# A change to a kernel

A Trainium2 kernel in raw Bass. Each change is traced through the code before it is run; then its result is given, and at the end why.

## The inputs

From the reference program:

~~~python
D_MODEL = 1024
BATCH = 1
SEQ = 256
DEPTH = 2
CONV_CH = D_MODEL // 2
CONV_WIDTH = 31
NSA_HEADS = 8
NSA_KV_HEADS = 2
HEAD_DIM = (D_MODEL // 2) // NSA_HEADS
CMP_BLOCK = 32
CMP_STRIDE = 16
CMP_HIDDEN = 256
SEL_BLOCK = 64
SEL_TOP_N = 16
WINDOW = 512
Q_BLOCK = 128
FORCE_SCORE = 1e4
SHORT_CONV_WIDTH = 3
MEM_LEN = 256
XA_HEADS = 4
XA_HEAD_DIM = D_MODEL // XA_HEADS
N_GROUPS = 4
EXPERTS_PER_GROUP = 8
N_EXPERTS = N_GROUPS * EXPERTS_PER_GROUP
EXPERT_HIDDEN = D_MODEL // 2
EXPERT_TOP_K = 2
DISPATCH_ROWS = 256
DN_ALPHA = (2 * DEPTH) ** 0.25
DN_BETA = (8 * DEPTH) ** -0.25
LN_EPS = 1e-5
NEG_INF = -1e30
KV_COLS = NSA_KV_HEADS * HEAD_DIM
EVEN_SPLIT_SIZES = (CONV_CH, CONV_CH, NSA_HEADS * HEAD_DIM, KV_COLS, KV_COLS, KV_COLS, KV_COLS, KV_COLS, KV_COLS, 3 * NSA_HEADS)
EVEN_IN_COLS = sum(EVEN_SPLIT_SIZES)
kernel_name = 'hybrid_conformer_nsa_shortconv_hmoe'
~~~

The reference program's inputs, by name, type and shape:

~~~text
x: float32 [1, 256, 1024]
mem: float32 [1, 256, 1024]
mem_wk: float32 [1024, 1024]
mem_wv: float32 [1024, 1024]
ev_w_in: float32 [1, 1024, 2328]
ev_conv_w: float32 [1, 31, 512]
ev_conv_b: float32 [1, 512]
ev_cnorm_g: float32 [1, 512]
ev_cnorm_b: float32 [1, 512]
ev_cmp_pe_k: float32 [1, 32, 64]
ev_cmp_w1_k: float32 [1, 2048, 256]
ev_cmp_w2_k: float32 [1, 256, 64]
ev_cmp_pe_v: float32 [1, 32, 64]
ev_cmp_w1_v: float32 [1, 2048, 256]
ev_cmp_w2_v: float32 [1, 256, 64]
ev_w_out: float32 [1, 1024, 1024]
od_w_in: float32 [1, 1024, 3072]
od_conv_w: float32 [1, 3, 1024]
od_w_out: float32 [1, 1024, 1024]
ln_mix_g: float32 [2, 1024]
ln_mix_b: float32 [2, 1024]
xa_wq: float32 [2, 1024, 1024]
xa_wo: float32 [2, 1024, 1024]
ln_xa_g: float32 [2, 1024]
ln_xa_b: float32 [2, 1024]
moe_wg: float32 [2, 1024, 4]
moe_bg: float32 [2, 4]
moe_we: float32 [2, 1024, 4, 8]
moe_be: float32 [2, 4, 8]
moe_w1: float32 [2, 32, 1024, 512]
moe_w3: float32 [2, 32, 1024, 512]
moe_w2: float32 [2, 32, 512, 1024]
ln_ffn_g: float32 [2, 1024]
ln_ffn_b: float32 [2, 1024]
~~~

## The kernel

This version passes the check below. Parts that the changes do not touch are left out, as marked.

~~~python
import math
from contextlib import ExitStack
import concourse.bass as bass
from concourse import mybir
F32 = mybir.dt.float32
BF16 = mybir.dt.bfloat16
U32 = mybir.dt.uint32
I32 = mybir.dt.int32
ACT = mybir.ActivationFunctionType
ALU = mybir.AluOpType
AX = mybir.AxisListType.X
P = 128
D = 1024
S = 256
TT = S // P
KC = D // P
DEPTH = 2
CONV_CH = D // 2
CC = CONV_CH // P
TAPS = 31
PAD = TAPS - 1
HEADS = 8
HD = (D // 2) // HEADS
CMP_STRIDE = 16
NCMP = (S - 32) // CMP_STRIDE + 1
XH = 4
NG = 4
EPG = 8
NE = NG * EPG
CAP = 32
Q = 4
ROUNDS = S // CAP
RING = 6
SLOTS = 10
SPARE = SLOTS - 1
AHEAD = 4
SETS = 3
TURNS = (NE + SETS - 1) // SETS
UNITS = NE + TT * S // CAP
ALPHA = (2 * DEPTH) ** 0.25
EPS = 1e-5
NEG = -1e30
GELU_A = 0.044715
GELU_B = 0.7978845608028654
LN_COUNT = 3 * DEPTH
C_CB, C_CG, C_CN, C_OD, C_PK, C_PV, C_ALL = 0, 4, 8, 12, 36, 52, 68
class Steps:
    def __init__(self, eng, sem):
        self.eng, self.sem, self.n = eng, sem, 0
    def mark(self, ins):
        ins.then_inc(self.sem, 1)
        self.n += 1
        return self.n
    def wait(self, n=None):
        self.eng.wait_ge(self.sem, self.n if n is None else n)
    def do(self, ins):
        self.mark(ins)
        self.wait()
def program(nc, T, out):
    ctx = ExitStack()
    with ctx:
        def sb(name, shape, dt=F32):
            return ctx.enter_context(nc.sbuf_tensor(name, shape, dt))
        def sem(name):
            return ctx.enter_context(nc.semaphore(name))
        ring = sb("ring", [P, RING, 4096])
        extra = []
        def views(name, *shapes):
            sizes = [math.prod(d) for d in shapes]
            region = sb(name, [P, max(4096, sum(sizes))])
            extra.append(region)
            found, at = [], 0
            for dims, n in zip(shapes, sizes):
                names = " ".join("abcd"[:len(dims)])
                found.append(region[:, at:at + n].rearrange(f"p ({names}) -> p {names}", **dict(zip("abcd", dims))))
                at += n
            return found
# ... lines 78 to 84 left out
        kept = nc.dram_tensor("mem_kept", [P, 4096], F32, kind="Internal").ap()
        gb = sb("gb", [P, 2, D])
# ... lines 87 to 109 left out
        zero16 = sb("zero16", [P, 512], BF16)
# ... lines 111 to 148 left out
        xgT, hid, hidT, th, glu, y, comb, disp, dispg = carve(xT, [
            ("k s", (KC, CAP)),
            ("n", (P,)), ("c s", (4, CAP)), ("n", (S,)), ("n", (S,)),
            ("n", (D // Q,)),
            ("n", (S,)),
            ("t s", (TT, CAP)),
# ... lines 155 to 157 left out
        mv = sb("mv", [P, TT, 2])
        rstd = sb("rstd", [P, TT, 1])
# ... lines 160 to 162 left out
        banks = [ctx.enter_context(nc.psum_tensor(f"bank{i}", [P, 512], F32)) for i in range(8)]
# ... lines 164 to 176 left out
        gb_loaded = sem("gb_loaded")
        stored = sem("stored")
# ... lines 179 to 182 left out
        dve_step = sem("dve_step")
# ... lines 184 to 186 left out
        conv_ready = sem("conv_ready")
        sq_ready = sem("sq_ready")
        convn_ready = sem("convn_ready")
        convt_ready = sem("convt_ready")
        a_out = sem("a_out")
        z_ready = sem("z_ready")
        blocks_ready = sem("blocks_ready")
        gelu_tanh = sem("gelu_tanh")
        gelu_out = sem("gelu_out")
        neg_max = sem("neg_max")
        prob_ready = sem("prob_ready")
        cmax = sem("cmax")
        cexp = sem("cexp")
        cprob = sem("cprob")
        half_scored = sem("half_scored")
        od_c = sem("od_c")
        ln_stats = sem("ln_stats")
        ln_rstd = sem("ln_rstd")
        n_ready = sem("n_ready")
        row_scale = [sem(f"row_scale{t}") for t in range(TT)]
        bank_stats = sem("bank_stats")
        act_plain = [sem(f"act_plain{t}") for t in range(TT)]
        dve_plain = sem("dve_plain")
        out_ready = sem("out_ready")
        x_ready = [sem(f"x_ready{t}") for t in range(TT)]
        xT_by_dve = sem("xT_by_dve")
        xT_by_act = sem("xT_by_act")
        gexp_in = sem("gexp_in")
        gexp = sem("gexp")
        eexp_in = sem("eexp_in")
        eexp = sem("eexp")
        mask_ready = sem("mask_ready")
        xa_done = sem("xa_done")
        counted = sem("counted")
        units_of_ready = sem("units_of_ready")
        first_ready = sem("first_ready")
        units_ready = sem("units_ready")
        class Family:
            def __init__(self, name):
                self.hid_done = sem(f"{name}_hid_done")
                self.tanh_done = sem(f"{name}_tanh_done")
                self.glu_done = sem(f"{name}_glu_done")
                self.hidden_ready = sem(f"{name}_hidden_ready")
                self.hidT_ready = sem(f"{name}_hidT_ready")
                self.comb_done = sem(f"{name}_comb_done")
                self.comb_ready = sem(f"{name}_comb_ready")
                self.y_done = sem(f"{name}_y_done")
                self.y_ready = sem(f"{name}_y_ready")
                self.scattered = sem(f"{name}_scattered")
# ... lines 236 to 242 left out
        bank_of, fills, rotation = {}, [0] * 8, [0]
        moe_base, moe_slots = [], []
        def slot_ap(s):
            return ring[:, s, :] if s < RING else extra[s - RING][:, 0:4096]
        def slot(key):
            return slot_ap(slot_of[key][0])
        def wait_loaded(eng, key):
            s, n = slot_of[key]
            eng.wait_ge(loaded[s], 16 * n)
        def claim(pe, key, bank=None):
            b = rotation[0] if bank is None else bank
            if bank is None:
                rotation[0] = (b + 1) % 8
            if fills[b]:
                pe.wait_ge(bank_drained[b], fills[b])
            fills[b] += 1
            bank_of[key] = (b, fills[b])
            return banks[b]
        def filled(ins, key):
            ins.then_inc(bank_filled[bank_of[key][0]], 1)
        def wait_filled(eng, key):
            b, n = bank_of[key]
            eng.wait_ge(bank_filled[b], n)
            return banks[b]
        def drained(ins, key):
            ins.then_inc(bank_drained[bank_of[key][0]], 1)
        def wait_drained(eng, key):
            b, n = bank_of[key]
            eng.wait_ge(bank_drained[b], n)
        def load_units(eng, L, e):
            at_ = bass.ds(e, 1) if not isinstance(e, int) else slice(e, e + 1)
            m = eng.value_load(units[0:1, L, 0, at_], min_val=0, max_val=ROUNDS)
            first = eng.value_load(units[0:1, L, 1, at_], min_val=0, max_val=UNITS - 1)
            return m, first
        block = ctx.enter_context(nc.Block())
        @block.sync
        def _(sp):
            at = [0]
            def wait_free(s):
                last = slot_last[s]
                if last is None:
                    return
                if len(last) == 2:
                    sp.wait_ge(last[0], last[1])
                else:
                    m, first = load_units(sp, last[1], last[2])
                    sp.wait_ge(last[0], first + m)
            def load(key, dst_view, src):
                s = at[0] % RING
                at[0] += 1
                wait_free(s)
                slot_uses[s] += 1
                slot_of[key] = (s, slot_uses[s])
                order.append(key)
                slot_last[s] = (weights_used, len(order))
                sp.dma_start(dst_view(ring[:, s, :]), src).then_inc(loaded[s], 16)
            def load_cols(key, w, c0, n=512):
                load(key, lambda r: r[:, 0:KC * n].rearrange("p (k n) -> p k n", k=KC),
                     w[:, c0:c0 + n].rearrange("(p k) n -> p k n", k=KC))
            def load_out(key, w, c0):
                load(key, lambda r: r.rearrange("p (k n) -> p k n", k=KC),
                     w[:, c0:c0 + 512].rearrange("(k p) n -> p k n", p=P))
            for t in range(TT):
                sp.dma_start(x[:, t, :], T["x"][0, t * P:(t + 1) * P, :]).then_inc(x_loaded[t], 16)
            av = T["ev_w_in"][0][:, 0:512].rearrange("(p k) n -> p k n", k=KC)
            sp.dma_start(ring[:, 0, :].rearrange("p (k n) -> p k n", k=KC)[:, :, 0:256], av[:, :, 0:256]).then_inc(av_first, 16)
            load("av", lambda r: r.rearrange("p (k n) -> p k n", k=KC)[:, :, 256:512], av[:, :, 256:512])
            load_cols("ag", T["ev_w_in"][0], 512)
            sp.dma_start(gb[:, :, :], T["mem"][0].rearrange("(t p) d -> p t d", p=P)).then_inc(mem_loaded, 16)
            load_cols("q", T["ev_w_in"][0], 1024)
            sp.dma_start(rows1[0:TAPS * CC, :], T["ev_conv_w"][0].rearrange("j (c p) -> (j c) p", p=P)).then_inc(rows_loaded, 16)
            for c, n in ((C_CB, "ev_conv_b"), (C_CG, "ev_cnorm_g"), (C_CN, "ev_cnorm_b")):
                sp.dma_start(rows2[c:c + CC, :], T[n][0].rearrange("(c p) -> c p", p=P)).then_inc(rows_loaded, 16)
            sp.dma_start(rows2[C_OD:C_OD + 24, :], T["od_conv_w"][0].rearrange("j (c p) -> (j c) p", p=P)).then_inc(rows_loaded, 16)
            for c, n in ((C_PK, "ev_cmp_pe_k"), (C_PV, "ev_cmp_pe_v")):
                sp.dma_start(rows2[c:c + 16, :], T[n][0].rearrange("(j l) d -> j (l d)", l=2)).then_inc(rows_loaded, 16)
            load_cols("kv", T["ev_w_in"][0], 1536)
            load_cols("kw", T["ev_w_in"][0], 2048, 280)
# ... lines 321 to 327 left out
            PARTS = ("moe_w1", "moe_w3", "moe_w2")
            def expert_weights(name, L, e):
                at_ = bass.ds(e, 1) if not isinstance(e, int) else slice(e, e + 1)
                return T[name][L][at_].rearrange("o (p k) n -> p (o k n)", p=P)
            for L in range(DEPTH):
# ... lines 333 to 335 left out
                else:
# ... lines 337 to 340 left out
                    load_out("wo_mix1b", T["od_w_out"][0], 512)
                    sp.dma_start(slot_ap(SPARE), kept[:, :]).then_inc(mem_back, 16)
                for h in range(2):
                    load_cols(f"xq{L}{h}", T["xa_wq"][L], 512 * h)
                for h in range(2):
                    load_out(f"xo{L}{'ab'[h]}", T["xa_wo"][L], 512 * h)
                if L == 0:
                    sp.wait_ge(mem_computed, 1)
                    sp.dma_start(kept[:, :], slot_ap(SPARE)).then_inc(mem_kept, 16)
                free = [(at[0] + k) % RING for k in range(RING)]
                slots = ((free[0], free[1], 6), (free[2], free[3], 7), (free[4], free[5], 8))
# ... lines 352 to 356 left out
                for j in range(SETS):
                    for m_ in range(3):
                        s = slots[j][m_]
                        wait_free(s)
                        sp.dma_start(slot_ap(s), expert_weights(PARTS[m_], L, j)).then_inc(loaded[s], 16)
                    if j == 1:
                        if L == 0:
                            sp.wait_ge(mem_kept, 16)
                        sp.wait_ge(xa_done, L + 1)
                        sp.dma_start(slot_ap(SPARE), expert_weights(PARTS[0], L, AHEAD)).then_inc(loaded[SPARE], 16)
                fam = families[L]
                used_up = (fam.hid_done, fam.hid_done, fam.y_done)
                def next_expert(e, j, parts=range(3)):
                    m, first = load_units(sp, L, e)
                    for m_ in parts:
                        s = slots[j][m_]
                        sp.wait_ge(used_up[m_], first + m)
                        sp.dma_start(slot_ap(s), expert_weights(PARTS[m_], L, e + SETS)).then_inc(loaded[s], 16)
                sp.wait_ge(units_ready, L + 1)
                for e in range(SETS):
                    next_expert(e, e, range(1, 3) if e + SETS == AHEAD else range(3))
                with sp.Fori(1, TURNS - 2) as i:
                    for j in range(SETS):
                        next_expert(i * SETS + j, j)
                for e in range((TURNS - 2) * SETS, NE - SETS):
                    next_expert(e, e % SETS)
                for e in range(NE - SETS, NE):
                    for m_ in range(3):
                        s = slots[e % SETS][m_]
                        slot_uses[s] += e // SETS + 1
                        slot_last[s] = (used_up[m_], L, e)
                at[0] = slots[(NE - SETS) % SETS][0]
            for t in range(TT):
                for done, h in enumerate((1, 0)):
                    hh = slice(512 * h, 512 * (h + 1))
                    sp.wait_ge(out_ready, 2 * t + done + 1)
                    sp.dma_start(out[0, t * P:(t + 1) * P, hh], x[:, t, hh]).then_inc(stored, 16)
            sp.wait_ge(stored, 32 * TT)
        @block.tensor
        def _(pe):
            mm = nc.tensor.matmul
            used = [0]
            def release(ins, key):
                assert order[used[0]] == key, (order[used[0]], key)
                used[0] += 1
                ins.then_inc(weights_used, 1)
            def keep_warm(ps, n):
                for _ in range(n):
                    mm(ps[:, :], zero16[:, 0:P], zero16[:, :], start=True, stop=True)
            def normal(i, t):
                if i % 3 == 2:
                    pe.wait_ge(act_plain[t], sum((Q, Q // 2)[t] for j in range(2, i + 1, 3)))
                    if t == 1:
                        pe.wait_ge(dve_plain, Q // 2 * (i // 3 + 1))
                else:
                    pe.wait_ge(n_ready, 2 * (2 * (i // 3) + i % 3) + t + 1)
            def turned(key, src, t, warm=0):
                for h in range(2):
                    ps = claim(pe, (key, t, h))
                    if h == 0:
                        keep_warm(ps, warm)
                        if key[0] == "n":
                            normal(key[1], t)
                    if key[0] == "x":
                        pe.wait_ge(x_loaded[t], 16)
                    for k in range(4):
                        cols_ = src[:, t, :].rearrange("p (q k) -> p k q", k=KC)[:, 4 * h + k, :]
                        ins = nc.tensor.transpose(ps[:, k * P:(k + 1) * P], cols_, ident[:, :])
                    filled(ins, (key, t, h))
            def transposed(key, src):
                for t in range(TT):
                    turned(key, src, t)
            AS_TURNED = [k for c in range(4) for k in (4 + c, c)]
            def fresh_part(i, k, t):
                c, h = k % 4, k // 4
                if c < 3:
                    pe.wait_ge((xT_by_act, xT_by_dve)[h], 3 * (TT * i + t) + c + 1)
                else:
                    wait_drained(pe, (("n", i), t, h))
            def wait_xT(key):
                for t in range(TT):
                    for h in range(2):
                        wait_drained(pe, (key, t, h))
            def by_weight(fresh, wkey, c0, rhs, ps, last):
                w = slot(wkey)[:, 0:KC * last].rearrange("p (k n) -> p k n", k=KC)
                for k in AS_TURNED:
                    if fresh is not None:
                        for t in range(TT):
                            fresh_part(fresh, k, t)
                    ins = mm(ps, w[:, k, c0:c0 + P], rhs[:, k, :], start=(k == 4), stop=(k == 3))
                return ins
# ... lines 448 to 463 left out
            def signal_release(key, tile):
                b, n = bank_of[tile]
                pe.wait_ge(bank_filled[b], n)
                release(pe.nop(), key)
# ... lines 468 to 556 left out
            SCORES, TURNED, MIXED = (0, 1, 2), (3, 4, 5, 6), 7
# ... lines 558 to 608 left out
            def memory_values(t, h):
                w = slot(f"mv{h}").rearrange("p (k n) -> p k n", k=KC)
                ps = claim(pe, ("mv", t, h))
                for k in range(KC):
                    ins = mm(ps[:, :], memT[:, k, t * P:(t + 1) * P], w[:, k, :], start=(k == 0), stop=(k == KC - 1))
                filled(ins, ("mv", t, h))
# ... lines 615 to 669 left out
            for L in range(DEPTH):
# ... lines 671 to 687 left out
                def xqueries(j):
                    wkey = f"xq{L}{j // 2}"
                    if j % 2 == 0:
                        wait_loaded(pe, wkey)
                    ps = claim(pe, ("xq", L, j))
                    for c in range(2):
                        ins = by_weight(3 * L if j + c == 0 else None, wkey, ((2 * j + c) % 4) * P, xT, ps[:, c * S:(c + 1) * S], 512)
                    filled(ins, ("xq", L, j))
                    if j % 2:
                        signal_release(wkey, ("xq", L, j))
                def xscores(h):
                    wait_drained(pe, ("xq", L, h))
                    ps = claim(pe, ("xs", L, h))
                    for t in range(TT):
                        for c in range(2):
                            ins = mm(ps[:, t * S:(t + 1) * S], qxT[:, 2 * h + c, t * P:(t + 1) * P],
                                     mem_kT[:, 2 * h + c, :], start=(c == 0), stop=(c == 1))
                    filled(ins, ("xs", L, h))
                def xattend(h):
                    pe.wait_ge(prob_ready, 2 * CC + L * XH + h + 1)
                    ps = claim(pe, ("xp", L, h))
                    for m in range(2):
                        for t in range(TT):
                            ins = nc.tensor.transpose(ps[:, (2 * m + t) * P:(2 * m + t + 1) * P],
                                                      prob[:, h % 2, t, m * P:(m + 1) * P], ident[:, :])
                    filled(ins, ("xp", L, h))
                def xweigh(h):
                    wait_drained(pe, ("xp", L, h))
                    ps = claim(pe, ("xo", L, h))
                    for c in range(2):
                        for m in range(2):
                            ins = mm(ps[:, c * S:(c + 1) * S], mem_v[:, m, (2 * h + c) * P:(2 * h + c + 1) * P],
                                     probT[:, h % 2, 0, m, :], start=(m == 0), stop=(m == 1))
                    filled(ins, ("xo", L, h))
                xqueries(0)
                xqueries(1)
                if L == 0:
                    for j in range(4):
                        wait_drained(pe, ("mk", j))
                        wait_drained(pe, ("mv", j % 2, j // 2))
                    pe.nop().then_inc(mem_computed, 1)
                else:
# ... lines 730 to 748 left out
                def logits(t, warm=0):
                    ps = claim(pe, ("lg", L, t))
                    keep_warm(ps, warm)
                    for k in AS_TURNED:
                        fresh_part(3 * L + 1, k, t)
                        ins = mm(ps[:, 0:NG + NE], xT[:, k, t * P:(t + 1) * P], wr[:, L, k, :], start=(k == 4), stop=(k == 3))
                    filled(ins, ("lg", L, t))
# ... lines 756 to 759 left out
                def start_sum(q, t):
                    n = D // Q
                    mm(acc[q][:, t * n:(t + 1) * n], residual[:, :], x[:, t, q * n:(q + 1) * n],
                       start=False, stop=False, skip_group_check=True)
# ... lines 764 to 786 left out
                def gather_tile(d, t):
                    w = D // Q
                    for q in range(Q):
                        ins = mm(bX[qs[q], 0:w], d[:, t, :], x[:, t, q * w:(q + 1) * w], start=(t == 0), stop=(t == TT - 1))
                    return ins
                def gather(fam, d):
                    gather_tile(d, 0)
                    gather_tile(d, 1).then_inc(fam.gather_done, 1)
                def hidden(fam, slots_, xg):
                    ws = [slot_ap(slots_[m]).rearrange("p (k a h n) -> p k h a n", k=KC, a=2, h=2) for m in range(2)]
                    for k in range(KC):
                        for m in range(2):
                            for h in range(2):
                                ins = mm(b1[qs[2 * m + h], 0:S], xg[:, k, :], ws[m][:, k, h, :, :],
                                         start=(k == 0), stop=(k == KC - 1))
                    ins.then_inc(fam.hid_done, 1)
                def turn(fam, dg):
                    for t in range(TT):
                        ins = nc.tensor.transpose(bY[:, S + t * P:S + (t + 1) * P], dg[:, t, :, :].rearrange("p q s -> p (q s)"), ident[:, :])
                    ins.then_inc(fam.comb_done, 1)
                def results(fam, slot_):
                    w = slot_ap(slot_).rearrange("p (c n) -> p c n", c=4)
                    n = D // Q
                    for c in range(4):
                        for q in range(Q):
                            ins = mm(bY[qs[q], 0:n], hidT[:, c, :], w[:, c, q * n:(q + 1) * n], start=(c == 0), stop=(c == 3))
                    ins.then_inc(fam.y_done, 1)
                def scatter(fam, cb, yy):
                    for t in range(TT):
                        for q in range(Q):
                            n = D // Q
                            ins = mm(acc[q][:, t * n:(t + 1) * n], cb[qs[q], t * P:(t + 1) * P], yy[qs[q], :],
                                     start=False, stop=False, skip_group_check=True)
                    ins.then_inc(fam.scattered, 1)
# ... lines 821 to 824 left out
                mm(bY[0:1, 64:64 + NE], units_of[:, :], ident[0:NE, 0:NE], start=True, stop=True)
                mm(bY[0:1, 64 + NE:64 + 2 * NE], units_of[:, :], tri[0:NE, 0:NE], start=True, stop=True).then_inc(first_ready, 1)
                for q in range(1, Q):
                    start_sum(q, 1)
                def unit_hidden(s, ready, n):
                    pe.wait_ge(fam.gathered, n)
                    pe.wait_ge(loaded[s[0]], ready[0])
                    pe.wait_ge(loaded[s[1]], ready[1])
                    hidden(fam, s, xgT)
                def unit_rest(s, ready, n):
                    pe.wait_ge(fam.y_ready, n)
                    scatter(fam, comb, y)
                    pe.wait_ge(fam.disp_gated, n)
                    turn(fam, dispg)
                    pe.wait_ge(fam.disp_built, n + 1)
                    gather(fam, disp)
                    pe.wait_ge(loaded[s[2]], ready[2])
                    pe.wait_ge(fam.comb_ready, n)
                    pe.wait_ge(fam.hidT_ready, n)
                    results(fam, s[2])
                def ready_at(j, i):
                    return [(i + (moe_base[L][s] + 1)) * 16 for s in moe_slots[L][j]]
# ... lines 847 to 849 left out
                    def expert(j):
                        m, first = load_units(pe, L, i * SETS + j)
                        s_, ready = moe_slots[L][j], ready_at(j, i)
                        before = nc.cur_bb
                        with pe.Fori(0, ROUNDS) as r:
                            unit_rest(s_, ready, first + r + 1)
                            pe.br_lt(pe.to_reg(m - r), 2, on_true=f"moe{L}_next{j}", on_false=f"moe{L}_again{j}")
                            nc.switch_bb(f"moe{L}_again{j}")
                            unit_hidden(s_, ready, first + r + 2)
                        pe.br(f"moe{L}_next{j}")
                        nc.switch_bb(f"moe{L}_next{j}", parent=before)
                        return m, first
                    def next_hidden(j, m, first):
                        at = ((j + 1) % SETS, i + (j + 1) // SETS)
                        unit_hidden(moe_slots[L][at[0]], ready_at(*at), first + m + 1)
                    m, first = expert(0)
                    next_hidden(0, m, first)
                    m, first = expert(1)
                    with pe.If(i < TURNS - 1):
                        next_hidden(1, m, first)
                        m2, first2 = expert(2)
                        next_hidden(2, m2, first2)
                    pe.nop()
                pe.wait_ge(fam.y_ready, first + m + 1)
                scatter(fam, comb, y)
                for q in range(Q):
                    filled(mm(acc[q][:, 0:8], zero16[:, 0:P], zero16[:, 0:8], start=False, stop=True, skip_group_check=True),
                           ("f", 3 * L + 2, q))
                if L + 1 < DEPTH:
                    turned(("n", 3 * L + 2), x, 0, 14)
                    turned(("n", 3 * L + 2), x, 1, 4)
        def gain(st, v, i, t):
            v.wait_ge(gb_loaded, 32 * (i + 1))
            for h in range(2):
                wait_filled(v, (("n", i), t, h))
            return st.mark(nc.vector.tensor_tensor(x[:, t, :], x[:, t, :], gb[:, 0, :], ALU.mult))
        def gain_bias(st, v, i, t, multiplied=None):
            st.wait(gain(st, v, i, t) if multiplied is None else multiplied)
            nc.vector.tensor_tensor(x[:, t, :], x[:, t, :], gb[:, 1, :], ALU.add).then_inc(x_ready[t], 1)
        def row_rstd(v, i, t, groups):
            nc.vector.bn_aggr(out=mv[:, t, :], in_=bn[:, t, 0:groups, :].rearrange("p a b -> p (a b)")).then_inc(ln_stats, 1)
        def to_xT(st, v, i, t):
            ps = wait_filled(v, (("n", i), t, 1))
            for k in range(4, KC):
                ins = nc.vector.tensor_scalar(xT[:, k, t * P:(t + 1) * P], ps[:, (k - 4) * P:(k - 3) * P],
                                              lngT[:, i, 0, k:k + 1], lngT[:, i, 1, k:k + 1], ALU.mult, ALU.add)
                if k < KC - 1:
                    ins.then_inc(xT_by_dve, 1)
            drained(ins, (("n", i), t, 1))
        def norm_dve(st, v, i, between=None, behind=None):
            if i == 0:
                v.wait_ge(small_loaded, 16 * 12)
            def stats(t, h):
                if i and h == 0:
                    v.wait_ge(x_ready[t], i)
                key = ("f", i, t, h)
                ps = wait_filled(v, key)
                xx = x[:, t, h * 512:(h + 1) * 512]
                drained(nc.vector.scalar_tensor_tensor(out=xx, in0=xx, scalar=ALPHA, in1=ps[:, :], op0=ALU.mult, op1=ALU.add), key)
                wait_drained(v, key)
                st.mark(nc.vector.bn_stats(out=bn[:, t, h, :], in_=xx))
            def plain(t):
                st.wait()
                row_rstd(v, i, t, 2)
                v.wait_ge(ln_rstd, 2 * i + t + 1)
                nc.vector.tensor_scalar(x[:, t, :], x[:, t, :], mv[:, t, 0:1], rstd[:, t, :], ALU.subtract, ALU.mult).then_inc(n_ready, 1)
            stats(0, 0)
            stats(0, 1)
# ... lines 918 to 925 left out
            else:
                st.wait()
                row_rstd(v, i, 1, 2)
                between()
                v.wait_ge(ln_rstd, 2 * i + 2)
                nc.vector.tensor_scalar(x[:, 1, :], x[:, 1, :], mv[:, 1, 0:1], rstd[:, 1, :], ALU.subtract, ALU.mult).then_inc(n_ready, 1)
                behind()
                to_xT(st, v, i, 1)
                return
            gain_bias(st, v, i, 1)
        MOE_ORDER = (2, 3, 0, 1)
        LAST = LN_COUNT - 1
        def moe_plain_by_act(i):
            return 2 * Q if i == LAST else Q + Q // 2
        def moe_norm_dve(st, v, i):
            L, n = i // 3, D // Q
            def stats(t, qs):
                for q in qs:
                    ps = wait_filled(v, ("f", i, q))
                    nc.vector.bn_stats(out=bn[:, t, q, :], in_=ps[:, t * n:(t + 1) * n]).then_inc(bank_stats, 1)
            def moments(t):
                v.wait_ge(bank_stats, 2 * Q * L + Q * (t + 1))
                row_rstd(v, i, t, Q)
            def shifts(t):
                v.wait_ge(ln_rstd, 2 * i + t + 1)
                nc.vector.scalar_tensor_tensor(out=shift[:, t, :], in0=mv[:, t, 0:1], scalar=-1.0, in1=rstd[:, t, :],
                                               op0=ALU.mult, op1=ALU.mult).then_inc(row_scale[t], 1)
            stats(0, range(Q))
            moments(0)
            stats(1, MOE_ORDER[:2])
            shifts(0)
            stats(1, MOE_ORDER[2:])
            moments(1)
            if i < LAST:
                shifts(1)
                v.wait_ge(row_scale[1], L + 1)
                v.wait_ge(act_plain[0], Q * (L + 1))
                for q in range(2):
                    ps = banks[bank_of[("f", i, q)][0]]
                    ins = nc.vector.tensor_scalar(x[:, 1, q * n:(q + 1) * n], ps[:, n:2 * n], mv[:, 1, 0:1], rstd[:, 1, :], ALU.subtract, ALU.mult)
                    ins.then_inc(dve_plain, 1)
                    v.wait_ge(dve_plain, Q // 2 * L + q + 1)
                    v.sem_inc(bank_drained[bank_of[("f", i, q)][0]], 1)
                to_xT(st, v, i, 0)
                to_xT(st, v, i, 1)
                gain_bias(st, v, i, 0)
                gain_bias(st, v, i, 1)
            else:
                v.wait_ge(gb_loaded, 32 * (i + 1))
                for t in range(TT):
                    for done, h in enumerate((1, 0)):
                        hh = slice(512 * h, 512 * (h + 1))
                        v.wait_ge(act_plain[t], (Q, Q // 2)[t] * L + 2 * (done + 1))
                        st.do(nc.vector.tensor_tensor(x[:, t, hh], x[:, t, hh], gb[:, 0, hh], ALU.mult))
                        nc.vector.tensor_tensor(x[:, t, hh], x[:, t, hh], gb[:, 1, hh], ALU.add).then_inc(out_ready, 1)
                        if t + done == 0:
                            shifts(1)
        def moe_norm_act(a, i):
            L, n = i // 3, D // Q
            for t in range(TT):
                a.wait_ge(row_scale[t], L + 1)
                for done, q in enumerate(MOE_ORDER):
                    if t == 1 and i < LAST and q < 2:
                        continue
                    ps = wait_filled(a, ("f", i, q))
                    if t == 0:
                        a.wait_ge(bank_stats, 2 * Q * L + Q + done + 1)
                    ins = nc.scalar.activation(x[:, t, q * n:(q + 1) * n], ps[:, t * n:(t + 1) * n], ACT.Identity,
                                               scale=rstd[:, t, :], bias=shift[:, t, :])
                    ins.then_inc(act_plain[t], 1)
            if i < LAST:
                a.wait_ge(act_plain[1], Q // 2 * (L + 1))
                for q in (2, 3):
                    a.sem_inc(bank_drained[bank_of[("f", i, q)][0]], 1)
        def norm_act(a, i):
            for t in range(TT):
                ps = wait_filled(a, (("n", i), t, 0))
                for k in range(4):
                    ins = nc.scalar.activation(xT[:, k, t * P:(t + 1) * P], ps[:, k * P:(k + 1) * P], ACT.Identity,
                                               scale=lngT[:, i, 0, k:k + 1], bias=lngT[:, i, 1, k:k + 1])
                    if k < 3:
                        ins.then_inc(xT_by_act, 1)
                drained(ins, (("n", i), t, 0))
        @block.vector
        def _(v):
            st = Steps(v, dve_step)
            tt, ts, stt, cp = nc.vector.tensor_tensor, nc.vector.tensor_scalar, nc.vector.scalar_tensor_tensor, nc.vector.tensor_copy
            nc.vector.memset(zero16[:, :], 0.0).then_inc(zero_ready, 1)
            nc.vector.memset(aT[:, :, 0:PAD], 0.0)
            nc.vector.memset(blocks[:, :, :, :, :], 0.0)
# ... lines 1016 to 1036 left out
            def compress_input(b, jh):
                tok = z[:, b, :, :].rearrange("p g (a r two) -> p r g a two", a=16, two=2)[:, :, :, :, 0]
                pos_ = cols[:, (C_PK, C_PV)[b] + 8 * jh:(C_PK, C_PV)[b] + 8 * jh + 8]
                for g in range(2):
                    ins = tt(blocks[:, b, 8 * jh:8 * jh + 8, g, 0:NCMP], tok[:, :, g, jh:jh + NCMP],
                             pos_.unsqueeze(2).to_broadcast([P, 8, NCMP]), ALU.add)
                ins.then_inc(blocks_ready, 1)
            base = st.n
            for k in range(TAPS):
                for c in range(CC):
                    w = cw[:, k * CC + c:k * CC + c + 1]
                    src = aT[:, c, k:k + S]
                    if k == 0:
                        st.mark(ts(oT[:, c, :], src, w, cols[:, C_CB + c:C_CB + c + 1], ALU.mult, ALU.add))
                        continue
                    st.wait(base + (k - 1) * CC + c + 1)
                    ins = stt(out=oT[:, c, :], in0=src, scalar=w, in1=oT[:, c, :], op0=ALU.mult, op1=ALU.add)
                    if k == TAPS - 10 and c == CC - 1:
# ... lines 1055 to 1073 left out
            for c in range(CC):
                st.mark(tt(oT[:, c, :], oT[:, c, :], scr[:, 1, :], ALU.mult))
            st.wait()
            for c in range(CC):
                ts(oT[:, c, :], oT[:, c, :], cols[:, C_CG + c:C_CG + c + 1], cols[:, C_CN + c:C_CN + c + 1],
                   ALU.mult, ALU.add).then_inc(convn_ready, 1)
            for c in range(CC):
                v.wait_ge(convt_ready, c + 1)
                st.mark(stt(out=oT[:, c, :], in0=aT[:, c, PAD:PAD + S], scalar=1.0, in1=oT[:, c, :], op0=ALU.add, op1=ALU.mult))
            st.wait()
            for c in range(CC):
                ts(oT[:, c, :], oT[:, c, :], 0.5, None, ALU.mult).then_inc(a_out, 1)
# ... lines 1086 to 1092 left out
            v.wait_ge(gelu_tanh, 1)
            stt(out=hh, in0=gt, scalar=1.0, in1=hh, op0=ALU.add, op1=ALU.mult).then_inc(gelu_out, 1)
            wait_drained(v, ("v", 0))
            wait_drained(v, ("v", 1))
            st.do(ts(gates[:, :, :], gates[:, :, :], 0.5, 0.5, ALU.mult, ALU.add))
            st.wait(zeros_set)
            v.wait_ge(consts_ready, 2)
            gv = gates[:, :, :].rearrange("p t (h b) -> p t h b", b=3)
# ... lines 1101 to 1130 left out
            def soft_in(c):
                o = 32 + 16 * (c % 2)
                ps = wait_filled(v, ("s", c, 0))
                nc.vector.tensor_reduce(stat[:, o:o + 4], ps[:, :].rearrange("p (n k) -> p n k", n=4), AX, ALU.max, negate=True).then_inc(neg_max, 1)
                for r in range(2):
                    ps = wait_filled(v, ("s", c, 1 + r))
                    nc.vector.tensor_reduce(stat[:, o + 8 + 2 * r:o + 10 + 2 * r], ps[:, :].rearrange("p (b k) -> p b k", b=2),
                                            AX, ALU.max, negate=True).then_inc(neg_max, 1)
            def soft_out(c, t):
                n = (t + 1) * P
# ... lines 1141 to 1152 left out
            def evac_pU(c):
                ps = wait_filled(v, ("pT", c, 2))
                drained(cp(probT[:, 0, :, :, P:S], ps[:, :].rearrange("p (b k q) -> p b k q", b=2, k=2)), ("pT", c, 2))
# ... lines 1156 to 1162 left out
            for L in range(DEPTH):
# ... lines 1164 to 1178 left out
                def x_in(h):
                    ps = wait_filled(v, ("xs", L, h))
                    o = 32 + 8 * (h % 2)
                    nc.vector.tensor_reduce(stat[:, o:o + 2], ps[:, :].rearrange("p (t k) -> p t k", t=2), AX, ALU.max, negate=True).then_inc(neg_max, 1)
                def x_out(h):
                    o = 32 + 8 * (h % 2)
                    wait_drained(v, ("xs", L, h))
                    s2 = stat[:, o + 2:o + 4]
                    st.do(nc.vector.reciprocal(s2, s2))
                    pv = prob[:, h % 2, :, 0:S]
                    tt(pv, pv, s2.unsqueeze(2).to_broadcast([P, 2, S]), ALU.mult).then_inc(prob_ready, 1)
# ... lines 1190 to 1197 left out
                def group_logits(t):
                    if t == 0:
                        v.wait_ge(bias_loaded, 32)
                    ps = wait_filled(v, ("lg", L, t))
                    st.do(tt(g8[:, t, 0:NG], ps[:, 0:NG], rbias[:, L, 0:NG], ALU.add))
                    drained(tt(lg[:, t, :, :], ps[:, NG:NG + NE].rearrange("p (g e) -> p g e", g=NG),
                               rbias[:, L, NG:NG + NE].rearrange("p (g e) -> p g e", g=NG), ALU.add), ("lg", L, t))
                    st.do(nc.vector.max(top[:, t, 0, :], g8[:, t, :]))
                    st.do(nc.vector.max_index(topi[:, t, 0, :], top[:, t, 0, :], g8[:, t, :]))
                def one_group(t):
                    st.do(cp(topf[:, t, 0, 0:1], topi[:, t, 0, 0:1]))
                    st.do(ts(other[:, t, :], iota[:, 0:NG], topf[:, t, 0, 0:1], NEG, ALU.not_equal, ALU.mult))
                    wait_drained(v, ("lg", L, t))
                    st.do(tt(lg[:, t, :, :], lg[:, t, :, :], other[:, t, :].unsqueeze(2).to_broadcast([P, NG, EPG]), ALU.add))
                def two_best(t):
                    every = lg[:, t, :, :].rearrange("p g e -> p (g e)")
                    st.do(nc.vector.max(top[:, t, 1, :], every))
                    st.do(nc.vector.max_index(topi[:, t, 1, :], top[:, t, 1, :], every))
                def two_experts(t):
                    st.do(cp(topf[:, t, 1, 0:2], topi[:, t, 1, 0:2]))
                    st.do(tt(e01[:, t, :, :], iota[:, 0:NE].unsqueeze(1).to_broadcast([P, 2, NE]),
                             topf[:, t, 1, 0:2].unsqueeze(2).to_broadcast([P, 2, NE]), ALU.is_equal))
                    tt(mask[:, t, :], e01[:, t, 0, :], e01[:, t, 1, :], ALU.add).then_inc(mask_ready, 1)
                def first_tile():
                    one_group(0)
                    two_best(0)
# ... lines 1224 to 1231 left out
                def exponents():
                    ts(rs[:, 0, :], top[:, :, 0, 0], -1.0, None, ALU.mult).then_inc(gexp_in, 1)
                    tt(rs[:, 2, :], top[:, :, 1, 1], top[:, :, 1, 0], ALU.subtract).then_inc(eexp_in, 1)
                def column(t_, e):
                    return t_[:, :, bass.ds(e, 1)] if not isinstance(e, int) else t_[:, :, e:e + 1]
                def build(e, r):
                    at_ = slice(1, 1 + CAP) if isinstance(r, int) else bass.ds(r * CAP + 1, CAP)
                    tt(disp, iota[:, at_].unsqueeze(1).to_broadcast([P, TT, CAP]),
                       column(place, e).to_broadcast([P, TT, CAP]), ALU.is_equal).then_inc(fam.disp_built, 1)
                def weight(e):
                    tt(dispg, disp.unsqueeze(2).to_broadcast([P, TT, Q, CAP]),
                       column(gate, e).unsqueeze(3).to_broadcast([P, TT, Q, CAP]), ALU.mult).then_inc(fam.disp_gated, 1)
                def take(fam, xg):
                    nc.vector.transpose(xg, banks[4][:, 0:S].rearrange("p (q k) -> p k q", k=KC)).then_inc(fam.gathered, 1)
                def silu_in(fam):
                    stt(out=glu, in0=th, scalar=1.0, in1=banks[5][0:P // 2, 0:S], op0=ALU.add, op1=ALU.mult).then_inc(fam.glu_done, 1)
                def glu_out(fam):
                    for a in range(2):
                        ins = stt(out=hid[a * 64:(a + 1) * 64, :], in0=glu[:, a * P:(a + 1) * P], scalar=0.5,
                                  in1=banks[5][P // 2:P, a * P:(a + 1) * P], op0=ALU.mult, op1=ALU.mult)
                    ins.then_inc(fam.hidden_ready, 1)
                def turn(fam):
                    nc.vector.transpose(hidT, hid.rearrange("p (q c) -> p c q", c=4)).then_inc(fam.hidT_ready, 1)
                def elements(n):
                    v.wait_ge(fam.tanh_done, n)
                    silu_in(fam)
                    v.wait_ge(fam.glu_done, n)
                    glu_out(fam)
                    v.wait_ge(fam.hidden_ready, n)
                    turn(fam)
# ... lines 1262 to 1313 left out
        def _(a):
# ... lines 1315 to 1386 left out
            def evac_pT(c):
                for r in range(2):
                    ps = wait_filled(a, ("pT", c, r))
                    st.mark(cp(probT[:, r, :, 0, 0:P], ps[:, 0:2 * P].rearrange("p (b q) -> p b q", b=2)))
                    drained(cp(pcT[:, r, :], ps[0:16, 2 * P:4 * P]), ("pT", c, r))
                ps = wait_filled(a, ("pT", c, 3))
                drained(cp(probT[:, 1, :, :, P:S], ps[:, :].rearrange("p (b k q) -> p b k q", b=2, k=2)), ("pT", c, 3))
            def evac_mv(t, h):
                ps = wait_filled(a, ("mv", t, h))
                drained(cp(mem_v[:, t, h * 512:(h + 1) * 512], ps[:, :]), ("mv", t, h))
            evac_mv(0, 0)
# ... lines 1398 to 1417 left out
            for L in range(DEPTH):
# ... lines 1419 to 1427 left out
                def evac_xq(j):
                    ps = wait_filled(a, ("xq", L, j))
                    drained(cp(qxT[:, 2 * j:2 * j + 2, :], ps[:, :].rearrange("p (c s) -> p c s", c=2)), ("xq", L, j))
                def xexps(h):
                    o = 32 + 8 * (h % 2)
                    a.wait_ge(neg_max, 3 * CC + L * XH + h + 1)
                    if h >= 2:
                        wait_filled(a, ("xp", L, h - 2))
                    ps = banks[bank_of[("xs", L, h)][0]]
                    act(prob[:, h % 2, 0, 0:S], ps[:, 0:S], ACT.Exp, bias=stat[:, o:o + 1], accum_out=stat[:, o + 2:o + 3])
                    drained(act(prob[:, h % 2, 1, 0:S], ps[:, S:2 * S], ACT.Exp, bias=stat[:, o + 1:o + 2], accum_out=stat[:, o + 3:o + 4]), ("xs", L, h))
                def evac_xo(h):
                    ps = wait_filled(a, ("xo", L, h))
                    drained(cp(oT[:, 2 * h:2 * h + 2, :], ps[:, :].rearrange("p (c s) -> p c s", c=2)), ("xo", L, h))
# ... lines 1442 to 1461 left out
                def first_half(fam, n1):
                    a.wait_ge(fam.hid_done, n1)
                    act(th, banks[5][0:P // 2, 0:S], ACT.Tanh, scale=0.5).then_inc(fam.tanh_done, 1)
                def second_half(fam, n1, cb, yy):
                    a.wait_ge(fam.comb_done, n1)
                    cp(cb, banks[7][:, S:2 * S]).then_inc(fam.comb_ready, 1)
                    a.wait_ge(fam.y_done, n1)
                    cp(yy, banks[7][:, 0:D // Q]).then_inc(fam.y_ready, 1)
                fam = families[L]
                a.wait_ge(units_ready, L + 1)
# ... lines 1472 to 1486 left out
        def _(g):
# ... lines 1488 to 1495 left out
            def small(dst, src):
                g.dma_start(dst, src).then_inc(small_loaded, 16)
# ... lines 1498 to 1502 left out
            for m in range(2):
                for s, n in enumerate(("ln_mix", "ln_xa", "ln_ffn")):
                    dst = lngT[:, :, m, :].rearrange("p (l s) k -> p s l k", s=3)[:, s, :, :]
                    g.dma_start(dst, T[f"{n}_{'gb'[m]}"].rearrange("l (p k) -> p l k", k=KC)).then_inc(small_loaded, 16)
            g.dma_start(rbias[:, :, 0:NG], T["moe_bg"].unsqueeze(0).to_broadcast([P, DEPTH, NG])).then_inc(bias_loaded, 16)
            g.dma_start(rbias[:, :, NG:NG + NE], T["moe_be"].rearrange("l g e -> l (g e)").unsqueeze(0).to_broadcast([P, DEPTH, NE])).then_inc(bias_loaded, 16)
            ms(ones[:, :], 1.0)
            ms(onesc[:, :], 1.0 / CONV_CH)
# ... lines 1511 to 1525 left out
            def load_gb(i):
                n = ("ln_mix", "ln_xa", "ln_ffn")[i % 3]
                for m in range(2):
                    g.dma_start(gb[:, m, :], T[f"{n}_{'gb'[m]}"][i // 3:i // 3 + 1, :].to_broadcast([P, D])).then_inc(gb_loaded, 16)
            def norm(i):
                for t in range(TT):
                    g.wait_ge(ln_stats, 2 * i + t + 1)
                    st.do(nc.gpsimd.tensor_scalar(vare[:, t, :], mv[:, t, 1:2], EPS, None, ALU.add))
                    nc.gpsimd.tensor_tensor(rstd[:, t, :], vare[:, t, :], half[:, t:t + 1], ALU.pow).then_inc(ln_rstd, 1)
            wait_filled(g, (("mem",), 0, 1))
            wait_filled(g, (("mem",), 1, 1))
            for i in range(4):
                wait_filled(g, ("pT", CC - 1, i))
            load_gb(0)
            def copy_ahead(L):
                fam, s = families[L], moe_slots[L][AHEAD % SETS][0]
                g.wait_ge(units_ready, L + 1)
                m, first = load_units(g, L, AHEAD - SETS)
                g.wait_ge(loaded[SPARE], 16 * (L + 1))
                g.wait_ge(fam.hid_done, first + m)
                nc.gpsimd.tensor_copy(slot_ap(s), slot_ap(SPARE)).then_inc(loaded[s], 16)
            for i in range(LN_COUNT):
                if i % 3 == 2:
                    copy_ahead(i // 3)
                norm(i)
                if i + 1 < LN_COUNT:
                    for t in range(TT):
                        g.wait_ge(x_ready[t], i + 1)
                    load_gb(i + 1)
_OUTS = [((1, S, D), "float32")]
def kernel(**inputs):
    import numpy as _np
    import concourse.bacc as _bacc
    from concourse import mybir as _mybir
    from concourse.bass_utils import run_bass_kernel_spmd as _run
    nc = _bacc.Bacc("TRN2", target_bir_lowering=False, num_devices=1)
    arrays, tensors = {}, {}
    for name, value in inputs.items():
        a = _np.ascontiguousarray(value)
        arrays[f"in_{name}_dram"] = a
        tensors[name] = nc.dram_tensor(f"in_{name}_dram", a.shape, _mybir.dt.from_np(a.dtype), kind="ExternalInput").ap()
    shape, dtype = _OUTS[0]
    out = nc.dram_tensor("out_0_dram", shape, _mybir.dt.from_np(_np.dtype(dtype)), kind="ExternalOutput").ap()
    program(nc, tensors, out)
    r = _run(nc, [arrays], core_ids=[0])
    return r.results[0]["out_0_dram"]
~~~

## The check

Each version is built for the chip and then run in the instruction-level simulator with its race detector on. The run must end, and the outputs must be finite and agree with the reference within bounds. A version can fail by a data race, a semaphore race, a deadlock, NaN or inf, wrong values, a read of memory that it has not written, or a refusal by the build. The simulator fills memory that was never written with NaN and refuses most reads of bytes that still belong to an earlier tile.

## Change 1, to the kernel above

~~~diff
--- before.py
+++ after.py
@@ -208,6 +208,7 @@
         act_plain = [sem(f"act_plain{t}") for t in range(TT)]
         dve_plain = sem("dve_plain")
         out_ready = sem("out_ready")
+        out_by_pool = sem("out_by_pool")
         x_ready = [sem(f"x_ready{t}") for t in range(TT)]
         xT_by_dve = sem("xT_by_dve")
         xT_by_act = sem("xT_by_act")
@@ -386,11 +387,10 @@
                         slot_uses[s] += e // SETS + 1
                         slot_last[s] = (used_up[m_], L, e)
                 at[0] = slots[(NE - SETS) % SETS][0]
-            for t in range(TT):
-                for done, h in enumerate((1, 0)):
-                    hh = slice(512 * h, 512 * (h + 1))
-                    sp.wait_ge(out_ready, 2 * t + done + 1)
-                    sp.dma_start(out[0, t * P:(t + 1) * P, hh], x[:, t, hh]).then_inc(stored, 16)
+            for t, h, ready, n in ((0, 1, out_ready, 1), (1, 1, out_ready, 2), (0, 0, out_by_pool, 1), (1, 0, out_ready, 3)):
+                hh = slice(512 * h, 512 * (h + 1))
+                sp.wait_ge(ready, n)
+                sp.dma_start(out[0, t * P:(t + 1) * P, hh], x[:, t, hh]).then_inc(stored, 16)
             sp.wait_ge(stored, 32 * TT)
         @block.tensor
         def _(pe):
@@ -871,10 +871,12 @@
                         next_hidden(2, m2, first2)
                     pe.nop()
                 pe.wait_ge(fam.y_ready, first + m + 1)
-                scatter(fam, comb, y)
                 for q in range(Q):
-                    filled(mm(acc[q][:, 0:8], zero16[:, 0:P], zero16[:, 0:8], start=False, stop=True, skip_group_check=True),
-                           ("f", 3 * L + 2, q))
+                    n = D // Q
+                    for t in range(TT):
+                        ins = mm(acc[q][:, t * n:(t + 1) * n], comb[qs[q], t * P:(t + 1) * P], y[qs[q], :],
+                                 start=False, stop=(t == TT - 1), skip_group_check=True)
+                    filled(ins, ("f", 3 * L + 2, q))
                 if L + 1 < DEPTH:
                     turned(("n", 3 * L + 2), x, 0, 14)
                     turned(("n", 3 * L + 2), x, 1, 4)
@@ -972,17 +974,29 @@
                 gain_bias(st, v, i, 1)
             else:
                 v.wait_ge(gb_loaded, 32 * (i + 1))
-                for t in range(TT):
-                    for done, h in enumerate((1, 0)):
-                        hh = slice(512 * h, 512 * (h + 1))
-                        v.wait_ge(act_plain[t], (Q, Q // 2)[t] * L + 2 * (done + 1))
-                        st.do(nc.vector.tensor_tensor(x[:, t, hh], x[:, t, hh], gb[:, 0, hh], ALU.mult))
-                        nc.vector.tensor_tensor(x[:, t, hh], x[:, t, hh], gb[:, 1, hh], ALU.add).then_inc(out_ready, 1)
-                        if t + done == 0:
-                            shifts(1)
+                v.wait_ge(ln_stats, 2 * i + 2)
+                halves = [slice(0, 512), slice(512, 1024)]
+                def centred_times_gain(h):
+                    for q in (2 * h, 2 * h + 1):
+                        qq = slice(q * n, (q + 1) * n)
+                        times_gain = st.mark(nc.vector.scalar_tensor_tensor(
+                            out=x[:, 1, qq], in0=banks[bank_of[("f", i, q)][0]][:, n:2 * n], scalar=mv[:, 1, 0:1],
+                            in1=gb[:, 0, qq], op0=ALU.subtract, op1=ALU.mult))
+                    return times_gain
+                def scaled_plus_bias(h, times_gain):
+                    st.wait(times_gain)
+                    nc.vector.scalar_tensor_tensor(out=x[:, 1, halves[h]], in0=x[:, 1, halves[h]], scalar=rstd[:, 1, :],
+                                                   in1=gb[:, 1, halves[h]], op0=ALU.mult, op1=ALU.add).then_inc(out_ready, 1)
+                times_gain = centred_times_gain(1)
+                v.wait_ge(act_plain[0], Q * L + 2)
+                st.do(nc.vector.tensor_tensor(x[:, 0, halves[1]], x[:, 0, halves[1]], gb[:, 0, halves[1]], ALU.mult))
+                nc.vector.tensor_tensor(x[:, 0, halves[1]], x[:, 0, halves[1]], gb[:, 1, halves[1]], ALU.add).then_inc(out_ready, 1)
+                v.wait_ge(ln_rstd, 2 * i + 2)
+                scaled_plus_bias(1, times_gain)
+                scaled_plus_bias(0, centred_times_gain(0))
         def moe_norm_act(a, i):
             L, n = i // 3, D // Q
-            for t in range(TT):
+            for t in range(TT if i < LAST else 1):
                 a.wait_ge(row_scale[t], L + 1)
                 for done, q in enumerate(MOE_ORDER):
                     if t == 1 and i < LAST and q < 2:
@@ -1552,6 +1566,11 @@
                     for t in range(TT):
                         g.wait_ge(x_ready[t], i + 1)
                     load_gb(i + 1)
+            h0 = slice(0, 512)
+            g.wait_ge(gb_loaded, 32 * LN_COUNT)
+            g.wait_ge(act_plain[0], Q * DEPTH)
+            st.do(nc.gpsimd.tensor_tensor(x[:, 0, h0], x[:, 0, h0], gb[:, 0, h0], ALU.mult))
+            nc.gpsimd.tensor_tensor(x[:, 0, h0], x[:, 0, h0], gb[:, 1, h0], ALU.add).then_inc(out_by_pool, 1)
 _OUTS = [((1, S, D), "float32")]
 def kernel(**inputs):
     import numpy as _np
~~~

### Trace

1. The diff, hunk by hunk.
   - Semaphore `out_by_pool` is added.
   - The sync output loop becomes four stores, waiting on `out_ready` 1, 2, 3 and `out_by_pool` 1.
   - On TensorE, the last scatter of each layer is written bank by bank. `filled` moves to its last matmul. The zero matmul and the last `fam.scattered` increment go.
   - On VectorE, the LAST branch takes token tile 1 straight from PSUM (`centred_times_gain`, `scaled_plus_bias`), handles the upper half of tile 0, and drops `shifts(1)`.
   - On ScalarE, `moe_norm_act` runs only t = 0 when i = LAST.
   - GpSimd finishes `x[:, 0, 0:512]`.

2. Stores. VectorE increments `out_ready` after (t0, h1), then (t1, h1), then (t1, h0). Values 1, 2, 3 match the tuples `(0, 1, out_ready, 1)`, `(1, 1, out_ready, 2)`, `(1, 0, out_ready, 3)`. (t0, h0) comes from GpSimd. The four stores add 64 to `stored`, and the last wait is 32 * 2 = 64. The counts close.

3. TensorE tail. For q = 0 the new code does t = 0 into columns 0:256 and t = 1 into 256:512 of `acc[0]`, then `filled`. It goes on to q = 1, 2, 3. These are the same eight products as `scatter`. All have `start=False`, so no bits are cleared.
   - The removed matmul added zeros, so values are unchanged.
   - It carried `stop=True` on columns 0:8 only. Now columns 256:512 carry it. The Trainium skill (PSUM page) gives the last flag no observable effect on hardware.
   - VectorE may now read bank q while TensorE writes q + 1. Those are different banks, and `wait_filled` covers bank q.

4. Does anybody need the lost `scattered` increment? No printed wait names `scattered`; the loops that overwrite `comb` and `y` are left out. After layer 0, `comb` and `y` lie in the region carved from `xT`. `to_xT` writes it only after the ("n", 2) transposes, which are TensorE work issued behind the scatter. TensorE matmuls complete in program order, so that reuse is covered. A wait for the final count in the left-out lines cannot be judged.

5. Arithmetic of tile 1. The first operation gives (psum − mean) * gain, and the second gives that * rstd + bias, which equals the old formula. `v.wait_ge(ln_stats, 2 * i + 2)` with i = 5 is 12, reached by VectorE's own twelfth `row_rstd`, so `mv[:, 1]` has landed. `rstd[:, 1]` is guarded by `ln_rstd` 12. `gb` is guarded by `gb_loaded` 192. Each operation has at most one PSUM tensor input and writes fp32 to SBUF, which is legal.

6. Same-engine dependencies. `scaled_plus_bias(1, times_gain)` waits for the count of q = 3, after q = 2 on the same queue. For h = 0 the argument runs first and its mark is awaited. Writing `x[:, 1, :]` needs TensorE's reads of x to be over. `stats` has waited for all four banks to be filled, and those matmuls come after the gathers. Closed.

7. Tile 0. ScalarE writes quarters in the order 2, 3, 0, 1. `act_plain[0]` is 4 after layer 0, then 5, 6, 7, 8. VectorE waits for 4 + 2 = 6, so quarters 2 and 3 are written. GpSimd waits for 4 * 2 = 8, so all four are written; it touches columns 0:512, disjoint from VectorE's 512:1024. Its add waits behind `st.do`, and its operands are in SBUF. `row_scale[1]` and `act_plain[1]` have no printed waiter left for LAST.

8. PSUM banks between ScalarE and VectorE. ScalarE at LAST reads `ps[:, 0:256]` of bank q, guarded by `row_scale[0]` 2 and `bank_stats >= 2Q*L + Q + done + 1`: 8 + 4 + 1 = 13 for q = 2, 14 for q = 3, 15 for q = 0, 16 for q = 1. That bank_stats wait holds ScalarE off a bank until VectorE's `stats(1, q)` has left it.
   Which line holds VectorE off the bank afterwards? After `moments(1)` VectorE waits `gb_loaded` and `ln_stats` 12, then `centred_times_gain(1)` reads `banks[...][:, 256:512]` for q = 2 and q = 3. Neither semaphore is raised by ScalarE. The `ln_rstd` 11 wait inside `shifts(0)` is GpSimd's. The first wait on `act_plain[0]` stands after those two reads.
   So ScalarE's activations on banks 2 and 3 and VectorE's reads of the same banks are unordered, on all 128 partitions. The skill's PSUM page says that two engines on one bank and quadrant at once collide, reads against reads and disjoint columns included, with wrong data.

9. The second pair. `centred_times_gain(0)` reads banks 0 and 1. The waits on ScalarE before it amount to `act_plain[0] >= 6`, which proves only quarters 2 and 3. Quarters 0 and 1 would need 8. Again no order. The i < LAST branch does have it: `v.wait_ge(act_plain[0], Q * (L + 1))` stands before VectorE's reads of banks 0 and 1. The old LAST branch read no PSUM in its tail, so it needed none.

10. How close in time are they? From `shifts(0)`, ScalarE spends two activations of 256 columns with two pointer operands, about 0.59 µs each by the skill's ScalarE figures, so bank 3 is held to near 1.1 µs. VectorE does two `bn_stats`, an aggregate and their waits, roughly 0.9 µs, then enters bank 2, then bank 3. The windows nearly touch. A detector that judges by order flags this; one that counts only overlap in simulated time might not.

11. Forecast. The sums, counts, GpSimd tail and stores close, and no cyclic wait appears in the printed lines. The riskiest new access is `centred_times_gain(1)` on banks 2 and 3, which no line orders against ScalarE's reads, followed by the same fault on banks 0 and 1. The expected first failure is a PSUM bank conflict. The remaining doubt is whether two unordered reads that miss each other in time are reported.

Verdict before the run: it fails with a data race (chance of passing: 38 in 100).

### Result

The version failed with a data race.

~~~text
PsumBankConflict: PSUM bank conflict (core 0): DVE READ(bank2) and the earlier Activation READ(bank2) both use PSUM bank 2, partitions 0-31, and nothing orders them: the earlier instruction is Activation instruction #410 and engine DVE is only synchronized with Activation instructions through #409.
Prior Instruction I-5534 : ACT Activation wait:S[bank_stats]>=13 out=[dt.float32@x_set+512:[[2048, 128], [1, 256]]] in=[dt.float32@bank2_set:[[512, 128], [1, 256]], dt.float32@shift_set:[[2, 128], [1, 1]], dt.float32@rstd_set:[[2, 128], [1, 1]], 0] func=ActivationFunctionType.Identity  update:S[act_plain0]++1
Current Instruction I-5026 : DVE TensorScalarPtr wait:S[ln_stats]>=12 out=[dt.float32@x_set+1536:[[2048, 128], [1, 256]]] in=[dt.float32@bank2_set+256:[[512, 128], [1, 256]], dt.float32@mv_set+2:[[4, 128], [1, 1]], dt.float32@gb_set+512:[[2048, 128], [1, 256]]] op0=AluOpType.subtract reverse0=False op1=AluOpType.mult reverse1=False apply_transpose=False is_tensor_scalar_addr=False is_scalar_tensor_tensor=True is_tensor_tensor_scan=False negate_second_output=False  update:S[dve_step]++1
~~~

## Trying a fix

Steps 8 and 9 found it. Activation #410, `bank_stats>=13`, is quarter 2 of tile 0; the DVE read at `bank2_set+256` with `ln_stats>=12` is `centred_times_gain(1)`. Banks 3, 0 and 1 need the same order: one `act_plain[0]` wait per quarter, following `MOE_ORDER`.

~~~diff
--- before.py
+++ after.py
@@ -979,4 +979,5 @@
                 def centred_times_gain(h):
                     for q in (2 * h, 2 * h + 1):
+                        v.wait_ge(act_plain[0], Q * L + MOE_ORDER.index(q) + 1)
                         qq = slice(q * n, (q + 1) * n)
                         times_gain = st.mark(nc.vector.scalar_tensor_tensor(
~~~

With L = 1 the waits are 5, 6, 7 and 8 for banks 2, 3, 0 and 1, exactly the counts ScalarE's four activations raise. ScalarE needs only `row_scale[0]`, filled banks and `bank_stats` up to 16, all issued earlier by VectorE, so no cycle arises. The stores and the GpSimd tail keep their counts. The remaining risk is a left-out wait on the dropped `scattered` increment, which seems unlikely. Chance of passing: 90 in 100.

The patched version passed the check.

The run confirms the repair in the simulator; the patched version was not run on a chip. The four waits cure the fault and give up VectorE's freedom to enter a bank before ScalarE leaves it. The old `v.wait_ge(act_plain[0], Q * L + 2)` now adds nothing. The forecast's "all issued earlier by VectorE" is wrong of the filled banks: TensorE raises those. Its word on left-out `scattered` waits was a guess.

## Why change 1 failed

The deciding rule, in the Trainium skill's PSUM page and in the message, is order per bank and quadrant, even for two reads of disjoint columns. A wait that holds ScalarE behind VectorE's statistics gives no order for VectorE's next read of that bank.

Before the change, the LAST branch took both tiles from `x` in SBUF, each half behind a wait on `act_plain[t]`, so its tail had no PSUM read to order.

On a chip an overlap raises `PSUM_COLLISION` and mostly gives the readers wrong data; whether these two overlap in time is not run.

The trace in hindsight. Steps 8 and 9 decided it and hold. Step 9's second pair, on banks 0 and 1, is not in the message but follows from the code: 6 < 8. The patched version orders it too. On the doubt of steps 10 and 11 about the checker, the message names the missing order as its ground; it does not show whether the two reads overlapped in simulated time. Step 10's VectorE duration was an estimate that no run tested. Step 4 left waits on `scattered` in left-out lines open; the patched version keeps that hunk unchanged and passes in the simulator.

To carry over. When a change lets two engines use one PSUM bank in the same 32-partition quadrant, check that every such pair of accesses is ordered, reads against reads and disjoint columns included. Where a bank passes from VectorE to ScalarE and back, the wait that orders the first handover does not order the second.
